# A change to a kernel

A Trainium2 kernel in Tile. Each change is traced through the code before it is run; then its result is given, and at the end why.

## The inputs

From the reference program:

~~~python
D_MODEL = 1024
BATCH = 1
SEQ = 256
DEPTH = 2
HEAD_DIM = 64
N_HEADS_A = 8
N_HEADS_B = 8
N_HEADS_C = 8
N_HEADS_D = 8
MOBA_BLOCK = 256
MOBA_TOPK = 3
MOBA_Q_CHUNK = 32
DILATED_BRANCHES = ((128, 1), (512, 4), (2048, 16))
Q_BLOCK = 128
MLA_Q_RANK = 256
MLA_KV_RANK = 256
MLA_NOPE_DIM = 64
MLA_ROPE_DIM = 32
MLA_V_DIM = 64
ROPE_THETA = 10000.0
REL_BUCKETS = 32
REL_MAX_DIST = 2048
D_FF = 2816
CONV_WIDTH = 3
NORM_EPS = 1e-6
N_EVEN = (DEPTH + 1) // 2
N_ODD = DEPTH // 2
AB_IN = 3 * HEAD_DIM * (N_HEADS_A + N_HEADS_B)
AB_OUT = HEAD_DIM * (N_HEADS_A + N_HEADS_B)
CD_IN = MLA_Q_RANK + MLA_KV_RANK + MLA_ROPE_DIM + 3 * HEAD_DIM * N_HEADS_D
CD_OUT = MLA_V_DIM * N_HEADS_C + HEAD_DIM * N_HEADS_D
N_META = 16
EPS = 1e-6
A_HEADS = 4
A_HEAD_DIM = 64
A_WIDTH = A_HEADS * A_HEAD_DIM
A_DECAY_RANK = 64
A_ICLR_RANK = 64
A_GATE_RANK = 128
A_GN_EPS = 64e-5
A_DECAY_SCALE = 0.6065306597126334
A_TOTAL = 3 * A_WIDTH + 2 * A_DECAY_RANK + 2 * A_ICLR_RANK + A_GATE_RANK
def setup_inputs(seed=0):
    out = dict(first_inputs(seed))
    for name, value in second_inputs(seed + 1).items():
        if name != "x":
            out[name + "_2"] = value
    return out
def setup_inputs(seed=0):
    import zlib
    import numpy as np
    out = dict(_drawn_inputs(seed))
    spreads = {}
    factors = {'mla_q_norm_g': 8.0,
     'ffn_conv_b': 2.738,
     'rw_gn_g_2': 5.429,
     'rw_gn_b_2': 5.88,
     'gl_norm_g_2': 5.336,
     'norm2_g_2': 3.317,
     'final_g_2': 2.76}
    for name, (base, spread) in spreads.items():
        noise = np.random.default_rng([zlib.crc32(name.encode()), seed]).standard_normal(out[name].shape)
        drawn = base * np.exp(spread * noise) if base else spread * noise
        out[name] = jnp.asarray(drawn.astype(out[name].dtype))
    for name, factor in factors.items():
        out[name] = (out[name] * factor).astype(out[name].dtype)
    return out
~~~

## The kernel

This version passes the check below. Parts that the changes do not touch are left out, as marked.

~~~python
import numpy as np
L, S, D, KD = 272, 256, 1024, 8
FF, FFE, NE, CAP = 2816, 1408, 16, 34
def _c(a):
    return np.ascontiguousarray(a)
def _cols(v):
    return np.asarray(v).reshape(-1, 128).T
def _slab(w):
    k, n = w.shape
    return w.reshape(k // 128, 128, n).transpose(1, 0, 2)
def _chunks(w, groups):
    return np.concatenate([_slab(w[:, g]).reshape(128, -1) for g in groups], axis=1)
# ... lines 13 to 38 left out
    return _c(np.concatenate(arrs, axis=1))
def constants():
# ... lines 41 to 64 left out
    oh = np.zeros((32, 384), f32)
    ok = (d >= 0) & (d < S)
    oh[_t5_bucket(np.maximum(d, 0)), np.arange(384)] = ok
    base_a = np.where(ok, 0.0, -1e30)
    mult = (d <= 128).astype(int) + ((d % 4 == 0) & (d <= 512)) + ((d % 16 == 0) & (d <= 2048))
# ... lines 70 to 89 left out
    for dd in range(2):
        f = (lambda a, b: a < b) if dd == 0 else (lambda a, b: a > b)
        g = (lambda a, b: a <= b) if dd == 0 else (lambda a, b: a >= b)
        parts = [g(pq, q64), f(pq, q64)]
# ... lines 94 to 103 left out
    for n in range(5):
        items.append((f"lv{n}", np.where(rev, lv[n, 1], lv[n, 0])))
    items.append(("id32", r32 == q[None]))
    t = np.arange(320)
    items.append(("gs", np.tile(np.concatenate([t % 64 != 0, t % 64 != 63]), (128, 1))))
    out["cst_2"] = _pack(C2, items)
    return out
# ... lines 111 to 117 stand in the diff
    A["xT"] = _c(_slab(_c(x.T)).reshape(128, -1))
    A["metaT"] = _c(_slab(_c(I["meta_2"].T)).reshape(128, -1))
    A["cT"] = _c(_cols(I["c"][0]))
    A["relT"] = _c(I["rel_bias"].T)
    v = []
    for l in range(2):
        v += [_cols(I["ada_b"][l]), _cols(I["mix_pre_g"][l]), _cols(I["mix_post_g"][l]), _cols(I["ffn_pre_g"][l]),
              _cols(I["ffn_post_g"][l])]
        v += [_cols(I["ffn_conv_w"][l][j]) for j in range(3)] + [_cols(I["ffn_conv_b"][l])]
    v += [_cols(I["mla_q_norm_g"][0]), _cols(I["mla_kv_norm_g"][0])]
    A["vec1"] = _c(np.concatenate(v, 1))
    v = []
    for l in range(2):
        g64 = np.asarray(I["gl_norm_g_2"][l])
        v += [_cols(I["norm1_g_2"][l]), _cols(I["rw_shift_2"][l][0]), _cols(I["rw_shift_2"][l][1])]
        v += [_cols(I["rw_w0_2"][l][d]) for d in range(2)] + [_cols(I["rw_a0_2"][l][d]) for d in range(2)]
        v += [_cols(I[n][l]) for n in ("rw_k_k_2", "rw_k_a_2", "rw_r_k_2", "rw_gn_g_2", "rw_gn_b_2", "df_subln_g_2")]
        v += [_cols(I["gl_gate_b_2"][l][d]) for d in range(2)] + [np.concatenate([g64, g64])[:, None]]
        v += [_cols(I["norm2_g_2"][l])]
    v += [_cols(I["final_g_2"])]
    A["vec2"] = _c(np.concatenate(v, 1))
    A["dlam"] = _c(np.broadcast_to(np.asarray(I["df_lam_2"]).reshape(1, 512), (128, 512)))
    sw = []
    for l in range(2):
        gate = np.zeros((128, 256), np.float32)
        for d in range(2):
# ... lines 144 to 150 stand in the diff
    w = lambda n: np.asarray(I[n])[0]
    A["ab_in"] = _c(w("ab_w_in").reshape(8, 128, 6, 512).transpose(2, 1, 0, 3).reshape(6, 128, 4096))
    A["ab_out"] = _c(w("ab_w_out").reshape(8, 128, 2, 512).transpose(2, 1, 0, 3).reshape(2, 128, 4096))
    A["cd_out"] = _c(w("cd_w_out").reshape(8, 128, 2, 512).transpose(2, 1, 0, 3).reshape(2, 128, 4096))
    ci = w("cd_w_in")
    main = np.concatenate([ci[:, :512], ci[:, 544:]], 1)
    A["cd_in"] = _c(main.reshape(8, 128, 4, 512).transpose(2, 1, 0, 3).reshape(4, 128, 4096))
    A["cd_kr"] = _c(_slab(np.concatenate([ci[:, 512:544], ci[:, 528:544], ci[:, 512:528]], 1)).reshape(128, 512))
    uq = w("mla_w_uq").reshape(256, 8, 96)
    uq = np.concatenate([uq, uq[:, :, 80:96], uq[:, :, 64:80]], 2).reshape(256, 1024)
    A["uqkv"] = _c(np.concatenate([_slab(uq).reshape(128, -1), _slab(w("mla_w_ukv")).reshape(128, -1)], 1))
    up = np.asarray(I["ffn_w_up"])
# ... lines 163 to 170 left out
    A["w_in2"] = _c(np.stack([_chunks(np.asarray(I["w_in_2"][l]), W2_GROUPS) for l in range(2)]))
    A["w_out2"] = _c(np.asarray(I["w_out_2"]).reshape(2, 8, 128, 2, 512)[:, MIX_ORDER].transpose(0, 3, 2, 1, 4)
                     .reshape(2, 2, 128, 4096))
    eg = [_r(0, 512), _r(512, 1024), _r(1024, 1408)]
    for n in ("1", "3"):
        e = np.asarray(I[f"e_w{n}_2"]).reshape(2, NE, 8, 128, FFE).transpose(0, 1, 3, 2, 4)
        o = np.empty((2, NE, 128, 8 * FFE), np.float32)
        off = 0
        for g in eg:
            m = 8 * len(g)
            o[..., off:off + m] = e[..., g].reshape(2, NE, 128, m)
            off += m
# ... lines 183 to 188 stand in the diff
WA = 3.0
WB = 2.0
TURNS = 1
DW = 1
SQ = 4
LAG = 4
LT = 1
# ... lines 196 to 219 left out
OP = mybir.AluOpType
AX = mybir.AxisListType
EPS = 1e-6
# ... lines 223 to 246 left out
        for _ in range(TURNS * len(self.q)):
# ... lines 248 to 259 left out
        if gen is not None and gen in self.q:
            self.q.remove(gen)
            self.q.appendleft(gen)
        while self.q and (gen is None or gen in self.q):
# ... lines 264 to 267 left out
class Kit:
    def __init__(self, ctx, tc, A, O):
        self.tc, self.nc, self.A, self.O, self.ctx = tc, tc.nc, A, O, ctx
# ... lines 271 to 274 left out
        self.ps = ctx.enter_context(tc.tile_pool(name="ps", bufs=8, space=bass.MemoryType.PSUM))
# ... lines 276 to 280 left out
        self.ident = self.cst("ident")
        self.ones = self.cst("ones")
# ... lines 283 to 287 left out
    def cst(self, name):
        o, n = CA[name]
        return self.ca[:, o:o + n]
    def bank(self, name="bank"):
        return self.ps.tile([128, 512], F32, name=name, tag="bank")
    def load(self, src, n=4096):
# ... lines 294 to 297 left out
        self.last = self.nc.sync.dma_start(out=t[:, :n], in_=src)
        return t
    def mm(self, out, lhsT, rhs, start=True, stop=True):
        self.nc.tensor.matmul(out, lhsT, rhs, start=start, stop=stop, skip_group_check=True)
    def mm3(self, out, a, b, start=True, stop=True):
        self.mm(out, a[0], b[0], start, False)
        self.mm(out, a[0], b[1], False, False)
        self.mm(out, a[1], b[0], False, stop)
# ... lines 306 to 313 left out
    def units(self, thunks, ahead=1):
        todo, ready = deque(thunks), deque()
        while todo or ready:
            while todo and len(ready) <= ahead:
                src = todo.popleft()()
                ready.append(self.split(src, src.shape[1]))
            yield ready.popleft()
    def cols(self, src, ms, nk=KD, width=512):
# ... lines 322 to 327 left out
    def rows(self, src):
        box = []
        def one(i):
            if not box:
                box.append(self.load(src))
            return box[0].rearrange("p (k n) -> p k n", k=KD)[:, 2 * i:2 * i + 2]
        return [lambda i=i: one(i) for i in range(4)]
    def tr(self, out, in_, n=None):
        k = in_.shape[0]
        self.nc.tensor.transpose(out, in_, self.ident[:k, :k] if n is None else n)
    def tr_mm(self, out, in_, n):
        self.mm(out, in_, n)
    def rstd(self, ps_cols, n, scale, eps=EPS):
        nc = self.nc
        v = self.tiny.tile([128, 24], F32, name="rv")
        nc.vector.tensor_scalar(v[:, :n], ps_cols, scale, eps, op0=OP.mult, op1=OP.add)
# ... lines 344 to 349 stand in the diff
    T0 = 16
    two = lambda t: (t[0], t[1])
    with ExitStack() as cx:
        K.hl = cx.enter_context(tc.tile_pool(name="hl1", bufs=HL1))
# ... lines 354 to 356 left out
        v1 = P1.tile([128, A["vec1"].shape[1]], F32, name="v1")
# ... lines 358 to 360 left out
        work = cx.enter_context(tc.tile_pool(name="wk1", bufs=1))
# ... lines 362 to 389 left out
        def need(l, third):
            g = ADA.get((l, third))
            if g is not None and (l, third) not in MOD:
                if g in fill.q:
                    fill.finish(g)
                else:
                    for _ in g:
                        pass
# ... lines 398 to 402 left out
            return t
        def gate_gain(l, g, s, name):
# ... lines 405 to 430 stand in the diff
                nc.vector.scalar_tensor_tensor(t, x[:, k, T0:], gs[:, k:k + 1], bc, op0=OP.mult, op1=OP.mult)
                nc.scalar.activation(hT[0][:, k], t, AF.Identity, bias=sh[:, k:k + 1])
# ... lines 433 to 440 left out
        def post_norm(st, z, last=False):
            fill(100.0)
            with tc.high_priority(offset=HP1):
                bc = scale_of(st)
                st = K.bank()
                for p in range(4):
                    zs = z[:, 2 * p:2 * p + 2]
                    nc.vector.tensor_tensor(zs, zs, bc[:, None, :].to_broadcast([128, 2, S]), op=OP.mult)
# ... lines 449 to 456 stand in the diff
        def fm(us, hT, emit, n=4, nk=KD):
            for i in range(0, n, 2):
                ps = K.bank()
                if i == 0:
                    w = [next(us), next(us)]
                    for k in range(nk):
                        for a in range(2):
                            K.mm3(ps[:, a * S:a * S + S], (w[a][0][:, k], w[a][1][:, k]), (hT[0][:, k], hT[1][:, k]),
                                  k == 0 and a == 0, k == nk - 1)
                    yield 0.654 * nk
# ... lines 467 to 519 left out
        def pv_heads(h, pr, v, heads, hh, o_ps):
            nk = h + 1
# ... lines 522 to 567 left out
        def even_mixer(hT, oT, cy, bias):
            P = cy.enter_context(tc.tile_pool(name="even", bufs=1))
# ... lines 570 to 601 left out
        def odd_mixer(hT, oT, cy, c1v):
            P = cy.enter_context(tc.tile_pool(name="odd", bufs=1))
# ... lines 604 to 626 left out
            def stick_b(h, G, zs, az):
                m, nk = G * 128, h + 1
# ... lines 629 to 637 left out
            def stick_c(h, js, hh, at, o_ps):
                nk, G = h + 1, len(js)
# ... lines 640 to 651 left out
            def mla_projs():
# ... lines 653 to 655 left out
                def wu(f):
                    if not wbox:
                        wbox.append(K.load(A["uqkv"]))
# ... lines 659 to 663 left out
                                      [:, :, 512 * g:512 * g + 512]) for g in range(2)]
                us = K.units(th)
# ... lines 666 to 675 stand in the diff
                        nc.vector.tensor_scalar(cr[:, c], pv[:, m], v1[:, og + c:og + c + 1], None, op0=OP.mult)
                yield from fm(us, hT, emit)
                w = next(us)
# ... lines 679 to 690 stand in the diff
                nc.vector.tensor_tensor(kf[64:96], t1[:, 0:1].to_broadcast([32, 8, S]),
                                        t1[:, 1:2].to_broadcast([32, 8, S]), op=OP.add)
                yield None
                bc = K.bank()
# ... lines 695 to 701 stand in the diff
                    nc.scalar.activation(cn[0][:, c], cr[:, c], AF.Copy)
                    nc.vector.tensor_tensor(cn[1][:, c], cr[:, c], cn[0][:, c].bitcast(F32), op=OP.subtract)
                yield None
                cq = [t[:, 0:2] for t in cn]
                for g in range(2):
                    w = next(us)
                    for i in range(2):
                        ps = K.bank()
                        for m in range(2):
                            c0 = 256 * i + 128 * m
                            for k in range(2):
                                K.mm3(ps[:, m * S:m * S + S], (w[0][:, k, c0:c0 + 128], w[1][:, k, c0:c0 + 128]),
                                      (cq[0][:, k], cq[1][:, k]), k == 0, k == 1)
                        pv = ps.rearrange("p (m t) -> p m t", m=2)
                        gs = slice(4 * g + 2 * i, 4 * g + 2 * i + 2)
# ... lines 717 to 725 left out
                for c0 in (0, 64):
                    src = ukv(wbox[0])[:, :, :, c0:c0 + 64]
# ... lines 728 to 759 left out
            def z_of(i):
                h, js = STEPS[i]
                G = len(js)
# ... lines 763 to 802 left out
        def conv_ffn(l, hT, gp, cy):
            P = cy.enter_context(tc.tile_pool(name="ffn", bufs=1))
# ... lines 805 to 807 left out
            NC_ = 22
# ... lines 809 to 838 left out
            gs = {}
# ... lines 840 to 883 left out
            last = [(next(us), gs.pop(c)) for c in range(NC_ - LT, NC_)]
# ... lines 885 to 891 left out
        def bias_table(BP, BG, BD):
# ... lines 893 to 900 left out
            gs = BG.tile([16, 384], F32, name="gs")
# ... lines 902 to 907 left out
            src = bass.AP(tensor=ap.tensor, offset=ap.offset, ap=[[1, 128], [384, 16], [1, 256]])
            return hk, src
        for l in range(2):
            with ExitStack() as cm:
# ... lines 912 to 914 left out
                with ExitStack() as cy:
                    MIXW[0] = cy.enter_context(tc.tile_pool(name="mixw", bufs=4))
                    K.widen(cy, f"wm{l}", (EXM0, 0)[l])
                    if l == 0:
                        BP = cy.enter_context(tc.tile_pool(name="bpre", bufs=1))
                        BD = cy.enter_context(tc.tile_pool(name="bdr", bufs=1, space=bass.MemoryType.DRAM))
                        with tc.tile_pool(name="bg", bufs=1) as BG:
# ... lines 922 to 924 left out
                    if l == 0:
                        nst = K.bank()
# ... lines 927 to 929 left out
                    with tc.high_priority(offset=HP1):
                        bc = scale_of(nst)
# ... lines 932 to 949 left out
                src = A["ab_out" if l == 0 else "cd_out"]
                us = K.units(K.cols(src[0], range(4)) + K.cols(src[1], range(4)))
                fill.add(ADA[l, 2])
                nst = out_proj(us, oT, gp, cm.enter_context(tc.tile_pool(name="zp", bufs=1)))
            tap(f"xm{l}", x)
            with ExitStack() as cy:
# ... lines 956 to 959 left out
                with tc.high_priority(offset=HP1):
                    bc = scale_of(nst)
# ... lines 962 to 964 left out
                pre_norm(hT, bc, gs_f, MOD[l, 1][:, 8:16])
                nst = conv_ffn(l, hT, gp_f, cy)
                if l == 0:
                    fill.add(ADA[1, 1])
            tap(f"xf{l}", x)
# ... lines 970 to 980 stand in the diff
    DEC = 0.6065306597126334
    with ExitStack() as c2x:
        P2 = c2x.enter_context(tc.tile_pool(name="p2", bufs=1))
        v2 = P2.tile([128, A["vec2"].shape[1]], F32, name="v2")
# ... lines 985 to 988 left out
        def derive(l, T):
# ... lines 990 to 1000 left out
            ls = T.tile([128, 2, 64], F32, name="lsc")
            for i in range(2):
                nc.vector.tensor_tensor_reduce(ls[:, i], dl[:, 128 * i:128 * i + 64], dl[:, 128 * i + 64:128 * i + 128],
# ... lines 1004 to 1011 left out
            return hw, oma, lam, sbl, sc_
# ... lines 1013 to 1020 stand in the diff
            b = K.bank()
            for t, r, n, c0 in TT3:
                K.tr(b[:, c0:c0 + n], col(t, r).to_broadcast([n, 128]), K.ident if t < 2 else K.ident[96:128, 96:128])
            return b[:, 0:L]
        def bcast_pair(pool, cols):
            w = pool.tile([128, 3, 2, 64], F32, name="bcw")
            nc.vector.tensor_copy(w, cols[:, :, :, None].to_broadcast([128, 3, 2, 64]))
            b = K.bank()
            for t, r, n, c0 in TT3:
                K.tr(b[:, c0:c0 + n], w[r, t].rearrange("p a b -> p (a b)"), K.ident if t < 2 else K.ident[96:128, 96:128])
            return b[:, 0:L]
        def proj(w, c0, n, uT, width):
            ps = K.bank()
            for k in range(KD):
# ... lines 1035 to 1041 stand in the diff
                nc.scalar.activation(dst[0][:, k], t, AF.Copy)
                (nc.gpsimd if k % 3 == 1 else nc.vector).tensor_tensor(dst[1][:, k], t, dst[0][:, k].bitcast(F32),
                                                                        op=OP.subtract)
        def proj3(w, n, uT):
            ps = K.bank()
            for k in range(KD):
                K.mm3(ps[:n, :L], (w[0][:, k], w[1][:, k]), (uT[0][:, k], uT[1][:, k]), k == 0, k == KD - 1)
            return ps
        def mixer(l, mixT, cm, nst):
            H = [slice(0, 64), slice(64, 128)]
            ch = lambda t: t.rearrange("p (c t) -> p c t", t=64)
            c5 = lambda t: t.rearrange("p (c n) -> p c n", c=5)
            M = cm.enter_context(tc.tile_pool(name="mx", bufs=1))
            c2 = M.tile([128, CONST["cst_2"].shape[1]], F32, name="c2")
            nc.sync.dma_start(out=c2, in_=A["cst_2"])
            sw = M.tile([128, 1024], F32, name="sw")
# ... lines 1058 to 1062 left out
            P = cm.enter_context(tc.tile_pool(name="mxp", bufs=1))
# ... lines 1064 to 1068 left out
            gate = P.tile([128, 2, L], F32, name="gate")
# ... lines 1070 to 1083 left out
            def project(R, U, DF, box):
                uT = [U.tile([128, KD, L], F32R, name=f"u{i}") for i in range(2)]
# ... lines 1086 to 1094 left out
                nts = R.tile([128, 3, L], F32, name="nts", tag="SK0")
# ... lines 1096 to 1184 left out
                for hp in range(2):
                    nc.vector.tensor_scalar(kk[:, hp, :L], kT[:, hp, :L], vec(l, "kk", 1, hp), None, op0=OP.mult)
                    sq = R.tile([128, L], F32, name="sqh", tag="og")
# ... lines 1188 to 1194 left out
                for hp in range(2):
                    bc = bcast_pair(R, kr_[:, :12].rearrange("p (t c) -> p t c", t=3)[:, :, 2 * hp:2 * hp + 2])
# ... lines 1197 to 1213 left out
            def directed(R, d, hp, rT, kT, kk, wd, ad, kds):
# ... lines 1215 to 1233 left out
                last = 63 if d == 0 else 0
# ... lines 1235 to 1261 left out
            def gla_decay(R, gq, gk, gad):
                f5 = five(R)
                la, ab = [f5[0], f5[2]], [f5[3], f5[4]]
# ... lines 1265 to 1276 left out
                for d in range(2):
# ... lines 1278 to 1285 left out
                    last = 63 if d == 0 else 0
# ... lines 1287 to 1303 left out
            def chains(R, hp, ob, W_):
# ... lines 1305 to 1329 left out
                T = tl("T", [10, 32], 2)
# ... lines 1331 to 1354 left out
                for lv in range(1, 5):
# ... lines 1356 to 1378 left out
                    T = Tn
# ... lines 1380 to 1382 left out
                ab = [(2, 3), (1, 0)]
# ... lines 1384 to 1472 left out
            def close(R, hp, ob):
# ... lines 1474 to 1487 left out
                bc = bcast_pair(R, r[:, :6].rearrange("p (t c) -> p t c", t=3))
# ... lines 1489 to 1492 left out
            def gla(G):
# ... lines 1494 to 1554 left out
                for hp in range(3):
                    if hp < 2:
# ... lines 1557 to 1568 left out
                        sq = G.tile([128, L], F32, name="gab", bufs=2)
                        nc.scalar.activation(sq, og[:, hp], AF.Square)
                    if hp > 0:
                        h = hp - 1
                        bc = bcast_pair(G, rs[h][:, :6].rearrange("p (t c) -> p t c", t=3))
# ... lines 1574 to 1582 left out
            def diff(E, box):
# ... lines 1584 to 1640 left out
                def sums(h):
                    st = K.bank()
                    sq = E.tile([128, L], F32, name="dsq")
                    nc.scalar.activation(sq, og[:, h], AF.Square)
                    for t, t0 in enumerate((0, 128, 144)):
                        K.mm(st[:, t:t + 1], sq[:, t0:t0 + 128], K.ones[:, 0:1])
                    return K.rstd(st[:, :3], 3, 1.0 / 128)
                def scaled(h, r):
                    bc = bcast_tok(lambda t, p: r[p, t:t + 1], 128)
# ... lines 1650 to 1652 left out
                work = items + ["end"]
# ... lines 1654 to 1683 left out
            with ExitStack() as cr:
                R = cr.enter_context(tc.tile_pool(name="rw", bufs=1))
# ... lines 1686 to 1689 left out
                with ExitStack() as cu:
# ... lines 1691 to 1693 left out
                    U = cu.enter_context(tc.tile_pool(name="mxu", bufs=1))
# ... lines 1695 to 1698 left out
                    fill.finish(box["others"])
                    K.hl = None
# ... lines 1701 to 1707 stand in the diff
                def w_out(c0, n, k0, nk):
                    def f():
                        if not slabs:
# ... lines 1711 to 1783 stand in the diff
                nc.vector.tensor_tensor(aff_s, lv, m[:, :, None].to_broadcast([128, 3, 16]), op=OP.subtract)
                nc.scalar.activation(aff_s, aff_s, AF.Exp)
                s = X.tile([128, 3], F32, name="rsum")
                nc.vector.tensor_reduce(s, aff_s, axis=AX.X, op=OP.add)
                nc.vector.reciprocal(s, s)
                nc.vector.tensor_tensor(aff_s, aff_s, s[:, :, None].to_broadcast([128, 3, 16]), op=OP.mult)
                pa = K.bank()
                K.tr(pa[0:16, 0:128], aff_s[:, 0])
# ... lines 1792 to 1806 stand in the diff
                    src = affT if rnd == 0 else wk
                    nc.vector.max(t8, src)
                    if rnd < 4:
# ... lines 1810 to 1815 stand in the diff
                nc.vector.tensor_tensor_scan(cq, one, gt, 0.0, op0=OP.mult, op1=OP.add)
                nc.vector.tensor_scalar(eq, affT, v34, None, op0=OP.is_equal)
# ... lines 1818 to 1860 stand in the diff
                    w1 = K.load(A["ew1"][l, e, :, off:off + 8 * n], 8 * n)
# ... lines 1862 to 1864 left out
                    for k in range(KD):
                        for i, w in enumerate((w1, w3)):
                            K.mm(pu[64 * i:64 * i + CAP, :n], xs[:, e // 4 % 2, k, CAP * (e % 4):CAP * (e % 4) + CAP], w[:, k * n:(k + 1) * n], start=k == 0,
                                 stop=k == KD - 1)
                    hb = hid[turn[0] % 3]
                    turn[0] += 1
                    nc.scalar.activation(hb[0:CAP, :n], pu[0:CAP, :n], AF.Copy)
                    nc.vector.tensor_copy(hb[64:64 + CAP, :n], pu[64:64 + CAP, :n])
                    pt = K.bank()
                    nf = n // 128
                    for f in range(nf):
                        K.tr(pt[:, 128 * f:128 * f + 128], hb[:, 128 * f:128 * f + 128])
                    pv = pt[:, :n].rearrange("p (f c) -> p f c", f=nf)
# ... lines 1878 to 1883 stand in the diff
                    for f in range(n):
                        for i in range(2):
                            K.mm(py[64 * i:64 * i + CAP, :], hT[:, f0 + f], w[:, f * 1024 + 512 * i:f * 1024 + 512 * i + 512],
                                 start=f0 + f == 0, stop=f0 + f == 10)
                ys = Y.tile([128, 512], F32, name="ys")
                nc.scalar.activation(ys[0:CAP], py[0:CAP], AF.Copy)
                nc.vector.tensor_copy(ys[64:64 + CAP], py[64:64 + CAP])
                for k in range(KD):
                    i = k // 4
                    r = slice(64 * i, 64 * i + CAP)
                    pc = K.bank()
# ... lines 1895 to 1903 stand in the diff
                one_expert(e)
            return nst
# ... lines 1906 to 1918 stand in the diff
                K.widen(ce, f"wx2{l}", EXTRA2)
                K.turn = 0
                tap(f"hm{l}", x)
                st = experts(l, ce, mixT, swr, st)
            tap(f"he{l}", x)
# ... lines 1924 to 1930 stand in the diff
                if k % 4 == 3:
# ... lines 1932 to 1935 left out
        K = Kit(ctx, tc, A, O)
        quiet = lambda name, t: None
        second_block(K, quiet, first_block(K, quiet))
def kernel(**inputs):
    import concourse.bacc as bacc
    from concourse.bass_utils import run_bass_kernel_spmd
    nc = bacc.Bacc("TRN2", target_bir_lowering=False, num_devices=1)
    arrays = {f"in_{k}": v for k, v in prep({k: np.asarray(v) for k, v in inputs.items()}).items()}
    A = {k[3:]: nc.dram_tensor(k, v.shape, F32, kind="ExternalInput").ap() for k, v in arrays.items()}
# ... lines 1945 to 1950 left out
~~~

## The check

Each version is built for the chip and then run in the instruction-level simulator with its race detector on. The run must end, and the outputs must be finite and agree with the reference within bounds. A version can fail by a data race, a semaphore race, a deadlock, NaN or inf, wrong values, a read of memory that it has not written, or a refusal by the build. The simulator fills memory that was never written with NaN and refuses most reads of bytes that still belong to an earlier tile. Tile gives a tile its slot at its first write; tiles of one tag take their slots in the order in which the code first writes them, while other ready work may be reordered; a deadlock over slots is found when the kernel is built. The race detector takes semaphore waits and drains, with what follows from them, as order. Queue order serves between TensorE's matmuls and transposes, except in the row-tile case below; on another engine it does not order a compute instruction's write after an earlier compute instruction's read, whatever the distance. It also counts as data races, when nothing orders them, two engines on one PSUM bank and 32-partition quadrant, reads included; two matmuls from different row tiles of one tiling mode into one bank and quadrant; and two Pool instructions in which different Q7 cores both read or both write the same 16 partitions, the cores being counted from each operand's start partition. A wait on an engine's compute instruction covers its earlier compute instructions. Most reads of SBUF or PSUM bytes last written under another tensor's name are refused, padding included.

## Change 1, to the kernel above

~~~diff
--- before.py
+++ after.py
@@ -111,7 +111,7 @@
 CONST = constants()
 V1 = dict(ada=0, mpre=48, mpost=56, fpre=64, fpost=72, cw=80, cb=212, n=256)
 V2 = dict(n1=0, sh=8, w0=26, a0=30, kk=34, ka=36, rk=38, gng=40, gnb=42, sub=44, gb=45, gn=47, n2=48, n=56)
-SW = dict(wup=0, aup=256, gup=512, gate=768, router=1024, n=1152)
+SW = dict(wup=0, aup=256, gup=512, gate=768, router=1024, sel=1168, n=1184)
 def prep(I):
     A = dict(CONST)
     x = np.asarray(I["x"])[0]
@@ -144,7 +144,8 @@
             gate[16 * d:16 * d + 16, 128 * d:128 * d + 128] = I["gl_gate_up_2"][l][d]
         sw.append(np.concatenate([np.asarray(I["rw_w_up_2"][l]).reshape(128, 256),
                                   np.asarray(I["rw_a_up_2"][l]).reshape(128, 256), I["rw_g_up_2"][l], gate,
-                                  _slab(np.asarray(I["router_2"][l])).reshape(128, -1)], 1))
+                                  _slab(np.asarray(I["router_2"][l])).reshape(128, -1), np.zeros((128, 16), np.float32),
+                                  np.tile(np.eye(32, 16, dtype=np.float32), (4, 1))], 1))
     A["sw"] = _c(np.stack(sw))
     A["ada"] = _c(np.asarray(I["ada_w"]).reshape(2, 4, 2, 128, 3, 2048).transpose(0, 4, 1, 3, 2, 5)
                   .reshape(2, 3, 4, 128, 4096))
@@ -183,6 +184,7 @@
         A[f"ew{n}"] = o
     A["ew2"] = _c(np.asarray(I["e_w2_2"]).reshape(2, NE, 11, 128, D).transpose(0, 1, 3, 2, 4))
     return A
+OX = 3
 FD = 3.0
 FG = 0.1
 FB = 0.1
@@ -344,6 +346,15 @@
         r = self.tiny.tile([128, 24], F32, name="rr")
         nc.gpsimd.tensor_tensor(r[:, :n], v[:, :n], self.cst("half")[:, :n], op=OP.pow)
         return r
+    def add_squares(self, st, k, sq):
+        j = 32 * (k % 4)
+        self.mm(st[j:j + 32, :sq.shape[1]], self.ones[:, 0:32], sq, start=k < 4, stop=k >= 4)
+    def token_sums(self, st, tiles, g4):
+        self.nc.scalar.activation(g4, st[:, :g4.shape[1]], AF.Copy)
+        out = self.bank()
+        for t, t0 in enumerate(tiles):
+            self.mm(out[:, t:t + 1], g4[:, t0:t0 + 128], self.ones[:, 0:1], start=t == 0)
+        return out
 def first_block(K, tap):
     tc, nc, A, fill = K.tc, K.nc, K.A, K.fill
     x = K.x
@@ -405,26 +416,25 @@
             t = P1.tile([128, KD], F32, name=name)
             nc.vector.tensor_tensor(t, s, vec(l, g, 8), op=OP.mult)
             return t
-        def sums(st, sq, first, last):
-            for h in range(2):
-                K.mm(st[:, h:h + 1], sq[:, 128 * h:128 * h + 128], K.ones[:, 0:1], start=first and h == 0, stop=last)
         def spread(r):
             bc = K.bank()
             for h in range(2):
                 K.tr(bc[:, 128 * h:128 * h + 128], r[:, h:h + 1].to_broadcast([128, 128]), K.ident)
             return bc[:, 0:S]
+        def squares():
+            return work.tile([128, 2, S], F32, name="sq2", bufs=SQ)
         def pair_sums(st, p, src, dve=False):
-            sq = work.tile([128, 2, S], F32, name="sq2", bufs=SQ)
+            sq = squares()
             if dve:
                 nc.vector.tensor_tensor(sq, src, src, op=OP.mult)
             else:
                 nc.scalar.activation(sq, src, AF.Square)
             for i in range(2):
-                sums(st, sq[:, i], p == i == 0, p == 3 and i == 1)
+                K.add_squares(st, 2 * p + i, sq[:, i])
         def x_pair(p):
             return x[:, 2 * p:2 * p + 2, T0:]
         def scale_of(st):
-            return spread(K.rstd(st[:, 0:2], 2, 1.0 / D))
+            return spread(K.rstd(K.token_sums(st, (0, 128), squares()[:, 0])[:, 0:2], 2, 1.0 / (32 * D)))
         def pre_norm(hT, bc, gs, sh):
             for k in range(KD):
                 t = work.tile([128, S], F32, name="h0", bufs=3)
@@ -449,8 +459,8 @@
                     (nc.vector if p % 2 == 1 else nc.gpsimd).tensor_tensor(x_pair(p), x_pair(p), zs, op=OP.add)
                     if last:
                         for k in (2 * p, 2 * p + 1):
-                            sq = work.tile([128, 2, S], F32, name="sq2", bufs=SQ).rearrange("p a b -> p (a b)")[:, :L]
-                            square_sums(K, sq, st, k, k == 0, k == KD - 1)
+                            sq = squares().rearrange("p a b -> p (a b)")[:, :L]
+                            square_sums(K, sq, st, k)
                     else:
                         pair_sums(st, p, x_pair(p))
             return st
@@ -666,10 +676,9 @@
                 og = 2 * V1["n"]
                 cr = WO.tile([128, 4, S], F32, name="cr")
                 sq = []
-                st = K.bank("mst")
                 def emit(i, ps):
                     pv = ps.rearrange("p (m t) -> p m t", m=2)
-                    sq.append(work.tile([128, 2, S], F32, name="sq2", bufs=SQ))
+                    sq.append(squares())
                     nc.scalar.activation(sq[i], pv, AF.Square)
                     for m in range(2):
                         c = 2 * i + m
@@ -679,12 +688,15 @@
                 kp = K.bank()
                 for k in range(KD):
                     K.mm3(kp[:64, :S], (w[0][:, k], w[1][:, k]), (hT[0][:, k], hT[1][:, k]), k == 0, k == 7)
+                p4, st = K.bank(), K.bank()
                 for c in range(4):
-                    for h in range(2):
-                        K.mm(st[:, 2 * (c // 2) + h:2 * (c // 2) + h + 1], sq[c // 2][:, c % 2, 128 * h:128 * h + 128],
-                             K.ones[:, 0:1], start=c == 0 and h == 0, stop=c % 2 == 1)
+                    K.mm(p4[32 * c:32 * c + 32, :S], K.ones[:, 0:32], sq[c // 2][:, c % 2])
+                g4 = squares()[:, 0]
+                nc.scalar.activation(g4, p4[:, :S], AF.Copy)
+                for h in range(2):
+                    K.mm(st[:, 2 * h:2 * h + 2], g4[:, 128 * h:128 * h + 128], K.cst("hb"), start=h == 0)
                 yield 4.0
-                r = K.rstd(st[:, 0:4], 4, 1.0 / 256)
+                r = K.rstd(st[:, 0:4], 4, 1.0 / (32 * 256))
                 t1 = WO.tile([32, 2, S], F32, name="kr1", bufs=1)
                 nc.vector.tensor_tensor(t1[:, 0], kp[0:32, :S], rope[0:32], op=OP.mult)
                 nc.vector.tensor_tensor(t1[:, 1], kp[32:64, :S], rope[32:64], op=OP.mult)
@@ -695,7 +707,7 @@
                 for part in range(2):
                     for h in range(2):
                         c = 2 * part + h
-                        K.tr(bc[:, 128 * c:128 * c + 128], r[:, c:c + 1].to_broadcast([128, 128]), K.ident)
+                        K.tr(bc[:, 128 * c:128 * c + 128], r[:, 2 * h + part:2 * h + part + 1].to_broadcast([128, 128]), K.ident)
                 for c in range(4):
                     b = bc[:, S * (c // 2):S * (c // 2) + S]
                     nc.vector.tensor_tensor(cr[:, c], cr[:, c], b, op=OP.mult)
@@ -970,11 +982,9 @@
         fill.finish()
         K.hl = None
         return nst
-def square_sums(K, sq, st, k, first, last):
-    nc = K.nc
-    nc.scalar.activation(sq, K.x[:, k], AF.Square)
-    for t, t0 in enumerate((0, 128, 144)):
-        K.mm(st[:, t:t + 1], sq[:, t0:t0 + 128], K.ones[:, 0:1], start=first and t == 0, stop=last)
+def square_sums(K, sq, st, k):
+    K.nc.scalar.activation(sq, K.x[:, k], AF.Square)
+    K.add_squares(st, k, sq)
 def second_block(K, tap, st=None):
     tc, nc, A, fill = K.tc, K.nc, K.A, K.fill
     x = K.x
@@ -1013,8 +1023,8 @@
         lam_init = lambda l: 0.8 - 0.6 * math.exp(-0.3 * l)
         with tc.tile_pool(name="p2d", bufs=1) as T2:
             derived = [derive(l, T2) for l in range(2)]
-        def token_scale(st):
-            r = K.rstd(st[:, 0:3], 3, 1.0 / D)
+        def token_scale(st, g4):
+            r = K.rstd(K.token_sums(st, (0, 128, 144), g4)[:, 0:3], 3, 1.0 / (32 * D))
             return bcast_tok(lambda t, p: r[p, t:t + 1], 128)
         TT3 = ((0, slice(0, 128), 128, 0), (1, slice(0, 128), 128, 128), (2, slice(96, 128), 32, 240))
         def bcast_tok(col, width):
@@ -1035,7 +1045,7 @@
                 K.mm(ps[:n, :L], w[:, k * width + c0:k * width + c0 + n], uT[:, k], start=k == 0, stop=k == KD - 1)
             return ps
         def norm_split(nts, gcols, dst, st):
-            bc = token_scale(st)
+            bc = token_scale(st, nts[:, 0])
             for k in range(KD):
                 t = nts[:, k % 3]
                 nc.vector.scalar_tensor_tensor(t, x[:, k], gcols[:, k:k + 1], bc, op0=OP.mult, op1=OP.mult)
@@ -1701,7 +1711,9 @@
                 E = cr.enter_context(tc.tile_pool(name="fi", bufs=1))
                 K.hl = cr.enter_context(tc.tile_pool(name="hl3", bufs=2))
                 mh, ml = (E.tile([128, 7, L], F32R, name=n) for n in ("mh", "ml"))
-                def halves(k, i):
+                SLOT = [1, 0, 1, 2, 3, 4, 5, 6]
+                def halves(k):
+                    i = SLOT[k]
                     nc.scalar.activation(mh[:, i], mixT[:, k], AF.Copy)
                     nc.vector.tensor_tensor(ml[:, i], mixT[:, k], mh[:, i].bitcast(F32), op=OP.subtract)
                 slabs = []
@@ -1711,73 +1723,72 @@
                             slabs.extend(K.load(A["w_out2"][l, h]) for h in range(2))
                         return slabs[c0 // 512].rearrange("p (k n) -> p k n", k=KD)[:, k0:k0 + nk, c0 % 512:c0 % 512 + n]
                     return f
-                us = K.units([w_out(256 * i, 256, k0, nk) for k0, nk in ((0, 4), (4, 3)) for i in range(4)]
-                             + [w_out(512 * h, 512, 7, 1) for h in range(2)])
-                def add_out(ks):
-                    for i in range(4):
+                us = K.units([w_out(256 * i, 256, 0, 4) for i in range(4)] + [w_out(256 * i, 256, 4, 3) for i in range(OX)]
+                             + [w_out(256 * i, 256, 7, 1) for i in range(OX)]
+                             + [w_out(256 * i, 256, 4, 4) for i in range(OX, 4)])
+                def add_out(ks, parts, st=None):
+                    for i in parts:
                         w = next(us)
                         for m in (2 * i, 2 * i + 1):
                             ps = K.bank()
                             c = slice(128 * (m % 2), 128 * (m % 2) + 128)
                             for n, k in enumerate(ks):
-                                K.mm3(ps[:, :L], (w[0][:, n, c], w[1][:, n, c]), (mh[:, k - 1], ml[:, k - 1]), n == 0,
+                                s_ = SLOT[k]
+                                K.mm3(ps[:, :L], (w[0][:, n, c], w[1][:, n, c]), (mh[:, s_], ml[:, s_]), n == 0,
                                       n == len(ks) - 1)
                             nc.vector.tensor_tensor(x[:, m], x[:, m], ps[:, :L], op=OP.add)
+                            if st is not None:
+                                square_sums(K, E.tile([128, L], F32, name="gab", bufs=2), st, m)
                             yield 0.35 * len(ks)
                 def out_first():
                     yield from box["diff"]
                     for k in (2, 3, 4, 5):
-                        halves(k, k - 1)
+                        halves(k)
                     yield 0.0
-                    yield from add_out((2, 3, 4, 5))
+                    yield from add_out((2, 3, 4, 5), range(4))
                     yield from gg
                     for k in (6, 7, 1):
-                        halves(k, k - 1)
+                        halves(k)
                     yield 0.0
-                    yield from add_out((6, 7, 1))
+                    yield from add_out((6, 7, 1), range(OX))
                 gg = fill.add(gla(E))
                 fill.add(out_first())
                 ob1 = K.bank("yacc")
                 weave([chains(R, 0, ob1, WB), close(R, 1, ob0)])
                 weave([close(R, 0, ob1)])
                 fill.finish()
-                halves(0, 0)
+                halves(0)
                 st = K.bank()
-                for h in range(2):
-                    w = next(us)
-                    for m in range(4 * h, 4 * h + 4):
-                        ps = K.bank()
-                        c = slice(128 * (m % 4), 128 * (m % 4) + 128)
-                        K.mm3(ps[:, :L], (w[0][:, 0, c], w[1][:, 0, c]), (mh[:, 0], ml[:, 0]))
-                        nc.vector.tensor_tensor(x[:, m], x[:, m], ps[:, :L], op=OP.add)
-                        square_sums(K, E.tile([128, L], F32, name="gab", bufs=2), st, m, m == 0, m == 7)
+                for _ in add_out((0,), range(OX), st):
+                    pass
+                for _ in add_out((6, 7, 1, 0), range(OX, 4), st):
+                    pass
                 K.hl = None
             return st
         def experts(l, ce, uT, swr, st):
             E = ce.enter_context(tc.tile_pool(name="ex", bufs=1))
             hid = [E.tile([128, 512], F32, name=f"hid{i}") for i in range(3)]
-            for t in hid:
-                nc.vector.memset(t, 0.0)
             utok = E.tile([128, 2, D], F32, name="utok")
-            utl = E.tile([16, D], F32, name="utl")
+            utl = E.tile([128, 256], F32, name="utl")
             aff_s = E.tile([128, 3, 16], F32, name="aff")
             affT = E.tile([16, L], F32, name="affT")
             slT = E.tile([16, L], F32, name="slT")
             oh = E.tile([128, 3, NE, CAP], F32, name="oh")
             with ExitStack() as ct:
                 X = ct.enter_context(tc.tile_pool(name="exr", bufs=1))
-                bc = token_scale(st)
+                bc = token_scale(st, X.tile([128, L], F32, name="g4"))
                 lt = K.bank()
                 for k in range(KD):
                     nc.vector.scalar_tensor_tensor(uT[:, k], x[:, k], vec(l, "n2", 8)[:, k:k + 1], bc, op0=OP.mult,
                                                    op1=OP.mult)
-                    K.mm(lt[0:16, :L], swr[:, 16 * k:16 * k + 16], uT[:, k], start=k == 0, stop=k == KD - 1)
+                    j = 32 * (k % 4)
+                    K.mm(lt[j:j + 32, :L], swr[:, 16 * k:16 * k + 32], uT[:, k], start=k < 4, stop=k >= 4)
                 tap(f"u2{l}", uT)
-                ls = X.tile([16, L], F32, name="rls")
-                nc.scalar.activation(ls, lt[0:16, :L], AF.Copy)
+                ls = X.tile([128, L], F32, name="rls")
+                nc.scalar.activation(ls, lt[:, :L], AF.Copy)
                 lg = K.bank()
                 for t, t0 in enumerate((0, 128, 144)):
-                    K.tr(lg[:, 16 * t:16 * t + 16], ls[:, t0:t0 + 128])
+                    K.mm(lg[:, 16 * t:16 * t + 16], ls[:, t0:t0 + 128], swr[:, 144:160], start=t == 0)
                 lv = lg[:, 0:48].rearrange("p (t e) -> p t e", t=3)
                 m = X.tile([128, 3], F32, name="rm")
                 nc.vector.tensor_reduce(m, lv, axis=AX.X, op=OP.max)
@@ -1792,15 +1803,18 @@
                 K.tr(pa[0:16, 128:256], aff_s[:, 1])
                 K.tr(pa[0:16, 240:272], aff_s[96:128, 2], K.ident[96:128, 96:128])
                 nc.scalar.activation(affT, pa[0:16, :L], AF.Copy)
+                pl = K.bank()
                 for q in range(2):
-                    pus = [K.bank() for _ in range(3)]
+                    pus = [K.bank() for _ in range(2)]
                     for k in range(4):
-                        kk_ = 4 * q + k
-                        for t, n in ((0, 128), (1, 128), (2, 16)):
-                            K.tr(pus[t][:n, 128 * k:128 * k + 128], uT[:, kk_, 128 * t:128 * t + n])
-                    nc.scalar.activation(utok[:, 0, 512 * q:512 * q + 512], pus[0], AF.Copy)
-                    nc.scalar.activation(utok[:, 1, 512 * q:512 * q + 512], pus[1], AF.Copy)
-                    nc.scalar.activation(utl[:, 512 * q:512 * q + 512], pus[2][0:16], AF.Copy)
+                        for t in range(2):
+                            K.tr(pus[t][:, 128 * k:128 * k + 128], uT[:, 4 * q + k, 128 * t:128 * t + 128])
+                    for t in range(2):
+                        nc.scalar.activation(utok[:, t, 512 * q:512 * q + 512], pus[t], AF.Copy)
+                for k in range(KD):
+                    j = 32 * (k % 4)
+                    K.tr_mm(pl[j:j + 32, 128 * (k // 4):128 * (k // 4) + 128], uT[:, k, 240:272], K.ident)
+                nc.scalar.activation(utl, pl[:, 0:256], AF.Copy)
                 wk = X.tile([16, L], F32, name="wk")
                 t8 = X.tile([16, 8], F32, name="t8")
                 for rnd in range(5):
@@ -1810,6 +1824,10 @@
                         nc.vector.match_replace(wk, t8, src, -1.0)
                 v34 = t8[:, 1:2]
                 gt, eq, cq = (X.tile([16, L], F32, name=n) for n in ("rgt", "req", "rcq"))
+                slz = X.tile([16, 4, 2, 16], F32, name="slz")
+                nc.gpsimd.memset(slz, 0.0)
+                for t in hid:
+                    nc.gpsimd.memset(t, 0.0)
                 one = X.tile([16, L], F32, name="rone")
                 nc.gpsimd.memset(one, 1.0)
                 nc.vector.tensor_scalar(gt, affT, v34, None, op0=OP.is_gt)
@@ -1818,43 +1836,37 @@
                 nc.vector.tensor_tensor_scan(slT, one, eq, cq[:, L - 1:L], op0=OP.mult, op1=OP.add)
                 nc.vector.tensor_tensor(slT, slT, eq, op=OP.mult)
                 nc.vector.copy_predicated(slT, gt.bitcast(I32), cq)
+                nc.gpsimd.tensor_copy(slz[:, :, 1], slT[:, None, 256:272].to_broadcast([16, 4, 16]))
                 ps = K.bank()
                 K.tr(ps[:, 0:16], slT[:, 0:128])
                 K.tr(ps[:, 16:32], slT[:, 128:256])
-                K.tr(ps[0:16, 32:48], slT[:, 256:272])
+                K.tr(ps[:, 32:48], slz.rearrange("p a b n -> p (a b n)"))
                 io = K.cst("iota")
                 sl_ = X.tile([128, 3, 16], F32, name="st")
-                nc.vector.tensor_copy(sl_[:, 0:2], ps[:, 0:32].rearrange("p (t e) -> p t e", t=2))
-                nc.vector.tensor_copy(sl_[0:16, 2], ps[0:16, 32:48])
+                nc.vector.tensor_copy(sl_, ps[:, 0:48].rearrange("p (t e) -> p t e", t=3))
                 for g in range(4):
                     gs = slice(4 * g, 4 * g + 4)
-                    for t, n in ((0, 128), (1, 128), (2, 16)):
-                        nc.vector.tensor_tensor(oh[:n, t, gs], io[:n, None, :].to_broadcast([n, 4, CAP]),
-                                                sl_[:n, t, gs, None].to_broadcast([n, 4, CAP]), op=OP.is_equal)
+                    for t in range(3):
+                        nc.vector.tensor_tensor(oh[:, t, gs], io[:, None, :].to_broadcast([128, 4, CAP]),
+                                                sl_[:, t, gs, None].to_broadcast([128, 4, CAP]), op=OP.is_equal)
             Y = ce.enter_context(tc.tile_pool(name="exw", bufs=2))
             xs = uT.rearrange("p k n -> p (k n)").rearrange("p (g k n) -> p g k n", g=2, k=KD)
             widths = (512, 512, 384)
             def gather(g):
                 for k0, n in ((0, 3), (3, 3), (6, 2)):
                     pg = K.bank()
+                    hot = [oh[:, t, 4 * g:4 * g + 4].rearrange("p e c -> p (e c)") for t in range(3)]
                     for k in range(n):
-                        o = pg[:, 136 * k:136 * k + 136]
-                        for t, m in ((0, 128), (1, 128), (2, 16)):
-                            src = utok[:, t] if t < 2 else utl
-                            K.mm(o, src[:, 128 * (k0 + k):128 * (k0 + k) + 128],
-                                 oh[:m, t, 4 * g:4 * g + 4].rearrange("p e c -> p (e c)"), start=t == 0, stop=t == 2)
+                        for t in range(2):
+                            K.mm(pg[:, 136 * k:136 * k + 136], utok[:, t, 128 * (k0 + k):128 * (k0 + k) + 128], hot[t],
+                                 start=t == 0, stop=False)
+                    for k in range(n):
+                        j, o = 32 * ((k0 + k) % 4), 128 * ((k0 + k) // 4)
+                        K.mm(pg[:, 136 * k:136 * k + 136], utl[j:j + 32, o:o + 128], hot[2][j:j + 32], start=False)
                     nc.scalar.activation(xs[:, g % 2, k0:k0 + n], pg[:, :136 * n].rearrange("p (k n) -> p k n", k=n), AF.Copy)
             turn = [0]
             nst = K.bank("nst")
             def one_expert(e):
-                sp = K.bank()
-                K.mm(sp[:, :L], K.ident[0:16, e:e + 1].to_broadcast([16, 128]), slT)
-                ap = K.bank()
-                K.mm(ap[:, :L], K.ident[0:16, e:e + 1].to_broadcast([16, 128]), affT)
-                ab = Y.tile([128, L], F32, name="ab")
-                nc.scalar.activation(ab, ap[:, :L], AF.Copy)
-                pe = Y.tile([128, L], F32, name="pe")
-                nc.vector.scalar_tensor_tensor(pe, sp[:, :L], K.cst("iotap"), ab, op0=OP.is_equal, op1=OP.mult)
                 hT = Y.tile([128, 11, CAP], F32, name="hT")
                 off = 0
                 for j, n in enumerate(widths):
@@ -1878,6 +1890,14 @@
                     sl = Y.tile([128, 4, CAP], F32, name="sl")
                     nc.scalar.activation(sl[:, :nf], pv[:, :, 0:CAP], AF.Silu)
                     nc.vector.tensor_tensor(hT[:, 4 * j:4 * j + nf], sl[:, :nf], pv[:, :, 64:64 + CAP], op=OP.mult)
+                sp = K.bank()
+                K.mm(sp[:, :L], K.ident[0:16, e:e + 1].to_broadcast([16, 128]), slT)
+                ap = K.bank()
+                K.mm(ap[:, :L], K.ident[0:16, e:e + 1].to_broadcast([16, 128]), affT)
+                ab = Y.tile([128, L], F32, name="ab")
+                nc.scalar.activation(ab, ap[:, :L], AF.Copy)
+                pe = Y.tile([128, L], F32, name="pe")
+                nc.vector.scalar_tensor_tensor(pe, sp[:, :L], K.cst("iotap"), ab, op0=OP.is_equal, op1=OP.mult)
                 py = K.bank()
                 for f0, n in ((0, 4), (4, 4), (8, 3)):
                     w = K.load(A["ew2"][l, e, :, f0:f0 + n].rearrange("p f n -> p (f n)"), n * 1024)
@@ -1895,9 +1915,9 @@
                     K.mm(pc[:, :L], ys[r, 128 * (k % 4):128 * (k % 4) + 128], pe[r])
                     nc.vector.tensor_tensor(x[:, k], x[:, k], pc[:, :L], op=OP.add)
                     if e == NE - 1 and k > 0:
-                        square_sums(K, Y.tile([128, L], F32, name="nsq"), nst, k - 1, k == 1, False)
+                        square_sums(K, Y.tile([128, L], F32, name="nsq"), nst, k - 1)
                 if e == NE - 1:
-                    square_sums(K, Y.tile([128, L], F32, name="nsq"), nst, KD - 1, False, True)
+                    square_sums(K, Y.tile([128, L], F32, name="nsq"), nst, KD - 1)
             for e in range(NE):
                 if e % 4 == 0:
                     gather(e // 4)
@@ -1906,13 +1926,13 @@
         if st is None:
             st = K.bank()
             for k in range(KD):
-                square_sums(K, P2.tile([128, L], F32, name="nsq"), st, k, k == 0, k == KD - 1)
+                square_sums(K, P2.tile([128, L], F32, name="nsq"), st, k)
         for l in range(2):
             with ExitStack() as ce:
                 MT = ce.enter_context(tc.tile_pool(name="mt", bufs=1))
                 mixT = MT.tile([128, KD, L], F32, name="mixT")
-                swr = MT.tile([128, 128], F32, name="swr")
-                nc.sync.dma_start(out=swr, in_=A["sw"][l, :, 1024:1152])
+                swr = MT.tile([128, 160], F32, name="swr")
+                nc.sync.dma_start(out=swr, in_=A["sw"][l, :, SW["router"]:])
                 with ExitStack() as cq:
                     st = mixer(l, mixT, cq, st)
                 tap(f"mix{l}", mixT)
@@ -1924,7 +1944,7 @@
         with ExitStack() as cf:
             F = cf.enter_context(tc.tile_pool(name="fin", bufs=1))
             o = F.tile([128, KD, S], F32, name="o")
-            bc = token_scale(st)
+            bc = token_scale(st, F.tile([128, L], F32, name="g4"))
             for k in range(KD):
                 nc.vector.scalar_tensor_tensor(o[:, k], x[:, k, 16:], v2[:, 2 * V2["n"] + k:2 * V2["n"] + k + 1],
                                                bc[:, 16:], op0=OP.mult, op1=OP.mult)
~~~

### Trace

1. Hunks in order.
   - `SW`/`prep`: sw grows to 1184 columns (router 1024:1152, zeros 1152:1168, sel 1168:1184). `OX = 3` is new.
   - `add_squares`/`token_sums`: sums of squares go into the four partition blocks of bank st, then through g4 into bank out.
   - First block: tag sq2 through `squares()`, and `scale_of` divides by 32·D. MLA: banks p4 and st, constant hb, r indexed 2h+part.
   - `square_sums`, `token_scale(st, g4)`, `norm_split` with nts[:, 0].
   - Output projection: `SLOT`, `us`, `add_out` with parts, tag gab.
   - Experts: utl becomes [128,256], router logits lt over four blocks, bank pl, slz, hid memsets on Pool, oh for 128 partitions, `gather` rewritten, sp/ap/pe moved later in `one_expert`.
   - Callers: swr is [128,160], and the final scale gets its own g4.

2. `add_squares`: k=0 writes st[0:32] with start; k=3 writes st[96:128] with start; k=4 returns to st[0:32] and accumulates; k=7 ends in st[96:128]. Could one block's start erase another's bits? The Trainium skill, PSUM page, says that a first matmul clears the bank only on the quadrants it writes, and each M=32 output is one quadrant. Contraction is over 128 partitions in all eight, so only column tiles differ, and these may share a bank. Closed.

3. `token_sums`: each quadrant holds 32 equal rows, so the product with ones over 128 partitions gives 32 times the total. The scale `1.0 / (32 * D)` matches. The first column starts, and the other columns find clear bits and overwrite. All 128 rows of st are written before the copy. The copied width is 256 for tiles (0,128) and 272 for (0,128,144), and 144+128=272 fits. The width of "ones" stands in left-out lines.

4. MLA: p4 blocks 0 and 1 (partitions 0..63) are q, blocks 2 and 3 are kv. With hb as a two-column indicator of 64-partition halves, st[:, 2h+part] results, and r is read as `2 * h + part`. The scale 1/(32·256) agrees. The definition of hb is in left-out lines. sq2 has four slots, with sq[0], sq[1] and g4 live, so three suffice.

5. Output projection units: four (k 0:4), three (4:7), three (7:8), one (4:8). Consumption: four for (2,3,4,5), three for (6,7,1), three for (0,), one for (6,7,1,0). The counts and nk agree. Slots: k=1 uses 0, k=6 uses 5, k=7 uses 6. k=0 reuses slot 1 after k=2's use in the first `add_out`, which `fill.finish()` places earlier in the code. Statistics run m=0..5, then 6 and 7, so every start precedes its accumulation. Closed.

6. Router: k=0 uses swr[:, 0:32], whose second 16 columns give finite junk in rows 16..31. k=3 uses 48:80; k=7 uses 112:144, ending in the zeros. The sel matrix at 144:160 is eye(32,16) four times, so rows 16..31 of each block get weight zero. lg[:, 16t:16t+16] is the sum over four blocks. Does the junk turn into NaN? It is a product of loaded data, so it stays finite. swr holds 160 columns, and 1184-1024 is 160. Closed.

7. Tail tokens: pl[j:j+32, 0:256] receives uT[:, k, 240:272] transposed. k=0 goes to rows 0..31, columns 0..127; k=4 to the same rows, columns 128..255; k=7 to rows 96..127, columns 128..255. Contraction is 128 deep, and every byte copied into utl is written. In slz, `memset` and then `[:, :, 1]` put zeros at 32a..32a+15 and the slots of tokens 256..271 at 32a+16..32a+31. Tokens 240..255 in utl thus meet slot 0, the same value unselected tokens carry, so they are not counted twice. oh[:, 2] is fully written. hid is cleared before the experts. The Pool writes start at partition 0, so the cores match.

8. `gather`, g=0, first trip k0=0, n=3, one bank pg, columns 0..135, 136..271, 272..407. Six 128-deep matmuls come first. Then `K.mm(pg[:, 136 * k:136 * k + 136], utl[j:j + 32, o:o + 128], hot[2][j:j + 32], start=False)` runs for k=0,1,2 with j=0, 32, 64. Each contracts 32 partitions starting at j, so the row tile is j, and each writes all 128 partitions of pg. Does anything order j=0 against j=32? Both are TensorE instructions with disjoint columns. No other engine touches pg between them, and no wait stands between them. The scalar copy reads pg only after all three.

9. The exact rule: the Trainium skill, PSUM page, measures two TensorE writes from different row tiles of one tiling mode into one bank × quadrant as a collision, with wrong sums or an error. The check counts that as a data race, and queue order does not serve across row tiles. Disjoint columns do not help, since the conflict is per bank and quadrant. The middle trip k0=3 has j=96, 0, 32, and the last, k0=6, has j=64, 96. Every pg of every group carries such a pair. The Tensor engine page of the Trainium skill adds that matmuls in distinct row groups start a few ns apart and run together, so the overlap is real.

10. Do the values themselves hold? The six full-depth matmuls set the bits of their columns. The start for k=1 clears the bits of k=0's columns, and start for k=2 clears those of 0 and 1. The tail matmul on k=0 then has start=False on cleared bits, so it would overwrite the utok sum instead of adding. Checking the t loop: k=0,t=0 starts, k=0,t=1 adds, k=1,t=0 starts and clears the whole bank's bits. So at the tail, columns 0..271 are overwritten and only 272..407 add. This is a second fault, giving wrong gathered rows for k=0 and 1 of each bank.

11. The moved sp/ap/pe block in `one_expert` still writes ab and pe before `pe[r]` is read. Banks sp and ap are read at once and released. Closed.

12. Ranking: both faults lie in `gather` and are certain on every schedule. The race is between adjacent tail matmuls of the first pg and would be reported while the run is going. The wrong values would appear only when outputs are compared, after the run. The race is therefore expected to be met first.

Verdict before the run: it fails with a data race (chance of passing: 3 in 100).

### Result

The version failed with a data race.

~~~text
PsumBankConflict: PSUM bank conflict (core 0): PE WRITE(bank_11710) and the earlier PE WRITE(bank_11710) both use PSUM bank 1, partitions 0-31, and nothing orders them: the earlier instruction is PE instruction #7394 and engine PE is only synchronized with PE instructions through #7387. PSUM collision: two Tensor Engine matmuls from different row tiles (stationary operands at SBUF partitions 0 and 32, tiling mode 32x128) write the same PSUM bank quadrant (partitions 0-127 and 0-127) without ordering. The PE array runs different row tiles of one tiling mode concurrently; on trn2 this is NRT error 1004 (PSUM_COLLISION) at 4 or more fp32 columns per matmul and silently wrong sums at 1-2 columns.
Prior Instruction I-11717 :  PE Matmult wait:S[Activation_49]>=787 out=[dt.float32@bank_11710_set:[[512, 128], [1, 136]]] in=[dt.float32@oh_11571_set+1088:[[1632, 32], [1, 136]], dt.float32@utl_11567_set:[[256, 32], [1, 128]]] start_tensor_calc=False stop_tensor_calc=True tile_size=(32, 128) tile_position=(0, 0) 
Current Instruction I-11718 :  PE Matmult out=[dt.float32@bank_11710_set+136:[[512, 128], [1, 136]]] in=[dt.float32@oh_11571_set+53312:[[1632, 32], [1, 136]], dt.float32@utl_11567_set+8192:[[256, 32], [1, 128]]] start_tensor_calc=False stop_tensor_calc=True tile_size=(32, 128) tile_position=(32, 0) 
~~~

## Trying a fix

Steps 8 and 9 found this: I-11717 and I-11718 are the `gather` tail matmuls at `j` = 0 and 32, sharing bank 1. A repair needs one row tile per `pg`. Step 10's erased sums must be mended too: only a bank's first matmul may start.

~~~diff
--- before.py
+++ after.py
@@ -1854,15 +1854,17 @@
             widths = (512, 512, 384)
             def gather(g):
-                for k0, n in ((0, 3), (3, 3), (6, 2)):
+                for q in range(4):
                     pg = K.bank()
                     hot = [oh[:, t, 4 * g:4 * g + 4].rearrange("p e c -> p (e c)") for t in range(3)]
-                    for k in range(n):
+                    j = 32 * q
+                    for k in range(2):
+                        c0 = 128 * (q + 4 * k)
                         for t in range(2):
-                            K.mm(pg[:, 136 * k:136 * k + 136], utok[:, t, 128 * (k0 + k):128 * (k0 + k) + 128], hot[t],
-                                 start=t == 0, stop=False)
-                    for k in range(n):
-                        j, o = 32 * ((k0 + k) % 4), 128 * ((k0 + k) // 4)
-                        K.mm(pg[:, 136 * k:136 * k + 136], utl[j:j + 32, o:o + 128], hot[2][j:j + 32], start=False)
-                    nc.scalar.activation(xs[:, g % 2, k0:k0 + n], pg[:, :136 * n].rearrange("p (k n) -> p k n", k=n), AF.Copy)
+                            K.mm(pg[:, 136 * k:136 * k + 136], utok[:, t, c0:c0 + 128], hot[t],
+                                 start=k == 0 and t == 0, stop=False)
+                    for k in range(2):
+                        K.mm(pg[:, 136 * k:136 * k + 136], utl[j:j + 32, 128 * k:128 * k + 128], hot[2][j:j + 32], start=False)
+                    nc.scalar.activation(xs[:, g % 2].rearrange("p (a r) n -> p a r n", r=4)[:, :, q],
+                                         pg[:, :272].rearrange("p (k n) -> p k n", k=2), AF.Copy)
             turn = [0]
             nst = K.bank("nst")
~~~

Each `pg` now holds slabs `q` and `q + 4`, whose tails both sit at row tile 32·q, so queue order serves. The single start leaves all later bits to decide between overwrite and add, so the tails add. Two outputs fill 272 columns. `gather` takes four banks instead of three, each released after its copy. The strided view of `xs` and parts of the change not yet reached by the failing run are the remaining risks, and they weigh little. Chance of passing: 85 in 100.

The patched version passed the check.

The patch removes both faults: the tails of each `pg` share one row tile, and one start governs both column ranges. That cures the hazard, though the patched version was not run on a chip. Neither part was tested alone. The two demands made before the patch were stricter than a repair needs. A wait between tails of different row tiles would order them in one `pg` too, and each column range may have its own start if its tail is added before the next start in that bank. Contracting 128 partitions with zeros outside each block would also avoid mixed row tiles.

## Why change 1 failed

The rule is the one that step 9 names: different row tiles of one tiling mode may not write one bank and quadrant unordered. The message gives error 1004 on trn2 at four or more fp32 columns per matmul, and each tail writes 136, so the hazard is real on a chip too. Before the change `utl` had 16 rows, so every tail contracted from partition 0, and each column range finished its sum before the next start.

The trace in hindsight. The forecast was right for the right cause; steps 8 and 9 decided it. Step 10 is false in its extent: "giving wrong gathered rows for k=0 and 1 of each bank". The bank with `(6, 2)` holds two blocks, so only its first is overwritten; two blocks are lost only in the banks with n=3. The rest of its bit arithmetic is right, but the wrong values were never run by themselves. Step 3 rested on the left-out "ones", step 4 on the unseen `hb`, and step 7 on the unseen `iota` not matching slot 0. The patched version keeps those parts, and its outputs agreed with the reference within bounds.

To carry over. When short contractions start at different row tiles, check that matmuls from different row tiles of one tiling mode never write one PSUM bank and quadrant without order, whatever their columns. When such terms are added after several groups in one bank, check which `start` last cleared the bits of each column range.
